# A change to a kernel

A Trainium2 kernel in raw Bass. Each change is traced through the code before it is run; then its result is given, and at the end why.

## The inputs

From the reference program:

~~~python
D_MODEL = 1024
BATCH = 1
SEQ = 1024
DEPTH = 2
HEAD_DIM = 64
Q_HEADS = 8
KV_HEADS = 2
GROUP = Q_HEADS // KV_HEADS
ATTN_WIDTH = Q_HEADS * HEAD_DIM
KV_WIDTH = KV_HEADS * HEAD_DIM
WINDOW = 128
BLOCK = 128
POOL_WIDTH = D_MODEL - ATTN_WIDTH
POOL_WINDOWS = (2, 4, 8, 16)
POOL_GROUPS = len(POOL_WINDOWS)
POOL_GC = POOL_WIDTH // POOL_GROUPS
EVEN_IN = ATTN_WIDTH + 2 * KV_WIDTH + ATTN_WIDTH + POOL_WIDTH + POOL_WIDTH
EVEN_MIX = ATTN_WIDTH + POOL_WIDTH
CONV_WIDTH = D_MODEL
CONV_K = 31
ODD_IN = 3 * CONV_WIDTH
EPS = 1e-6
NEG = -1e30
N_EVEN = (DEPTH + 1) // 2
N_ODD = DEPTH // 2
DEPTH_2 = 1
N_META = 16
D_MIX = D_MODEL
D_ATTN = D_MIX // 2
N_ATTN_HEADS = D_ATTN // HEAD_DIM
D_CONV = D_MIX - D_ATTN
N_CONV_GROUPS = D_CONV // HEAD_DIM
CONV_WIDTH_2 = 3
D_FF = 4 * D_MODEL
Q_BLOCK = 128
EPS_2 = 1e-5
NEG_INF = -1e30
D_IN_PROJ = 3 * D_ATTN + N_ATTN_HEADS + 3 * D_CONV
_drawn_inputs = setup_inputs
def setup_inputs(seed=0):
    out = dict(first_inputs(seed))
    for name, value in second_inputs(seed + 1).items():
        if name != "x":
            out[name + "_2"] = value
    return out
def setup_inputs(seed=0):
    import zlib
    import numpy as np
    out = dict(_drawn_inputs(seed))
    spreads = {}
    factors = {'a_sinks': 3.003,
     'c_ln_b': 3.596,
     'norm_mix_g_2': 3.249,
     'out_norm_g_2': 40.784,
     'norm_mlp_g_2': 12.432,
     'final_norm_g_2': 19.163}
    for name, (base, spread) in spreads.items():
        noise = np.random.default_rng([zlib.crc32(name.encode()), seed]).standard_normal(out[name].shape)
        drawn = base * np.exp(spread * noise) if base else spread * noise
        out[name] = __import__('jax').numpy.asarray(drawn.astype(out[name].dtype))
    for name, factor in factors.items():
        out[name] = (out[name] * factor).astype(out[name].dtype)
    return out
~~~

## The kernel

This version passes the check below. Parts that the changes do not touch are left out, as marked.

~~~python
from contextlib import ExitStack
import concourse.bass as bass
from concourse import mybir
ALU = mybir.AluOpType
ACT = mybir.ActivationFunctionType
AX = mybir.AxisListType
F32 = mybir.dt.float32
F32R = mybir.dt.float32r
BF16 = mybir.dt.bfloat16
I32 = mybir.dt.int32
P = 128
S = 1024
D = 1024
KD = D // P
NB = S // P
HALF = 512
HD = 64
HEADS = 8
GROUP = 4
# ... lines 20 to 25 stand in the diff
WINDOWS = (2, 4, 8, 16)
EPS_A, EPS_B = 1e-6, 1e-5
QK_SCALE = HD ** -0.5
C_IN0 = 0
C_OUT0 = C_IN0 + 18
C_IN1 = C_OUT0 + KD
C_OUT1 = C_IN1 + 3 * KD
C_IN2 = C_OUT1 + KD
C_OUT2 = C_IN2 + 25
C_MLP = C_OUT2 + KD
FG = 4
NG = DF // (FG * P)
C_END = C_MLP + 2 * NG * FG
Q0, K0, V0, U0, GB0, GA0 = 0, 4, 5, 6, 10, 14
USE0 = KD
USE_MLP = USE0 + C_MLP
SP_IN0, SP_OUT0, SP_IN1, SP_OUT1, SP_IN2, SP_MLP = range(6)
G_PRE0, G_POST0, G_PRE1, G_POST1, G_DWB, G_LNG, G_LNB, G_MIX, G_OUTN, G_MLP = range(10)
NGAIN = 10
N_PRE0, N_POST0, N_PRE1, N_LN, N_POST1, N_MIX, N_MLP = range(7)
NORM_EPS = (EPS_A, EPS_A, EPS_A, EPS_A, EPS_A, EPS_B, EPS_B)
class Signal:
# ... lines 48 to 50 left out
    def by(self, ins):
        self.n += 1
        ins.then_inc(self.sem, 1)
        return self.n
def pieces(lo, hi):
    while lo < hi:
        end = min(hi, (lo // HALF + 1) * HALF)
        yield lo, end
        lo = end
def build(nc, x, meta, weights, gains, taps, pool_w, pool_scale, conv_w, b_f, sinks, final_g, out):
    with ExitStack() as ctx:
        top = [-(-nc.sbuf_base // 64) * 64]
        def fixed(name, shape, dt=F32):
            t = nc.alloc_sbuf_tensor_at(name, shape, dt, offset=top[0])
            size = 2 if dt == BF16 else 4
            for n in shape[1:]:
                size *= n
            top[0] += -(-size // 32) * 32
            return t
        def at(name, shape, offset, dt=F32):
            return nc.alloc_sbuf_tensor_at(name, shape, dt, offset=offset)
# ... lines 72 to 85 stand in the diff
        MASKB = fixed("MASKB", [P, P], BF16)
        COLSEL = fixed("COLSEL", [P, 15])
        ROWSEL = fixed("ROWSEL", [8, 8, P])
        GAINS = fixed("GAINS", [P, NGAIN, KD])
        PSCALE = fixed("PSCALE", [P, 4])
        CONVW = fixed("CONVW", [P, 4, 3])
# ... lines 92 to 107 stand in the diff
        SSUM = at("SSUM", [P, S], area + 61440 + 8192)
        P0 = at("P0", [P, 18, S], area)
        PAD = [at(f"PAD{n}", [P, 16 + S], area + 65024 + 4160 * n) for n in range(2)]
        PW = at("PW", [P, 4, P], area + 73728)
        VT0 = at("VT0", [P, NB, P], o_xh)
        BIAS = at("BIAS", [P, HEADS, 2 * P], o_xh + 4096)
        YT0 = at("YT0", [P, 2, GROUP * HD], o_xh + 12288)
        SS0 = at("SS0", [P, 2, GROUP, 2 * P], o_xl)
        PT0 = at("PT0", [P, 2 * GROUP, P], o_xl + 8192)
        G1 = at("G1", [P, KD, TAPS - 1 + S], area)
# ... lines 118 to 124 stand in the diff
        K2 = at("K2", [P, 4, L], area)
        KL2 = at("KL2", [P, 4, L], area, F32R)
        CU = at("CU", [P, 4, L], area + 16640)
        Q2 = at("Q2", [P, 4, S], area + 33280)
        QL2 = at("QL2", [P, 4, S], area + 33280, F32R)
        VF = [at(f"VF{n}", [P, L], area + 49664 + 4160 * n) for n in range(2)]
        T2 = [at(f"T2_{n}", [P, L], area + 49664 + 4160 * n) for n in range(2)]
        CUMH = at("CUMH", [8, L], area + 57984, F32R)
# ... lines 133 to 140 stand in the diff
        KE = [[at(f"KE{r}{e}", [P, LP], o_m[r] + 4608 * e, F32R) for e in range(2)] for r in range(2)]
        QE = [[at(f"QE{r}{e}", [P, S], o_m[r] + 9216 + 4096 * e, F32R) for e in range(2)] for r in range(2)]
        o_s = (o_xh, o_xh + 12800)
        KK = [at(f"KK{e}", [P, LP], o_s[e], F32R) for e in range(2)]
        QQ = [at(f"QQ{e}", [P, S], o_s[e] + 4608, F32R) for e in range(2)]
        QM = [at(f"QM{e}", [P, S], o_s[e] + 8704, F32R) for e in range(2)]
# ... lines 147 to 153 stand in the diff
        CVL = at("CVL", [P, 4, L], area + 16640, F32R)
        XD = nc.dram_tensor("x_kept", (P, KD, S), F32, kind="Internal").ap()
        CUMD = nc.dram_tensor("cum_rows", (HEADS, 2, L), F32, kind="Internal").ap()
        AH = at("AH", [P, 2, FG, S], area, F32R)
        AL = at("AL", [P, 2, FG, S], area + 32768, F32R)
        TM = at("TM", [P, 2, S], area + 65536)
        GFIN = at("GFIN", [P, D], o_xh)
        OT = at("OT", [P, 2, D], o_xh + 4096)
        OSQ = at("OSQ", [P, D], o_xh + 12288)
        PS = ctx.enter_context(nc.psum_tensor("PS", [P, 8 * HALF], F32))
        def slot(n):
            return PS[:, (n % 2) * S:(n % 2 + 1) * S]
        def bank(b, n=1):
            return PS[:, b * HALF:(b + n) * HALF]
# ... lines 168 to 177 left out
        consts = sem("consts")
        psum_full = sem("psum_full")
        evacuated = sem("evacuated")
        x_hi = sem("x_hi")
# ... lines 182 to 270 left out
        I_C, I_B, I_F, I_V, I_K, I_Q = 0, 8, 12, 13, 17, 21
# ... lines 272 to 295 left out
        def _(sp):
# ... lines 297 to 302 left out
            def keep_x():
                sp.wait_ge(x_split, KD * (SP_IN2 + 1))
# ... lines 305 to 313 left out
            def extended(c):
# ... lines 315 to 320 left out
                for e in range(2):
                    own, first = slice(HD * e, HD * (e + 1)), HD * (1 - e)
                    sp.dma_start(KE[r][e][own, 0:L].bitcast(F32), KH2[own, :].bitcast(F32)).then_inc(ext_in[r], 16)
                    sp.dma_start(QE[r][e][own, :].bitcast(F32), QH2[own, :].bitcast(F32)).then_inc(ext_in[r], 16)
                    sp.dma_start(KE[r][e][first:first + 2, 0:L].bitcast(F32), CUMD[2 * c + e]).then_inc(ext_in[r], 16)
            def slots(h):
# ... lines 327 to 333 left out
                sp.dma_start(KK[e][own, 0:L].bitcast(F32), KH2[own, :].bitcast(F32)).then_inc(slot_in[e], 16)
                sp.dma_start(KK[e][other, 0:L].bitcast(F32), KL2[own, c, :].bitcast(F32)).then_inc(slot_in[e], 16)
# ... lines 336 to 349 left out
            for c in range(C_IN2 + 6):
                load(c)
            keep_x()
            for c in range(C_IN2 + 6, C_IN2 + I_F + 6):
                load(c)
            keep_cum()
            for c in range(C_IN2 + I_F + 6, C_OUT2):
# ... lines 357 to 372 left out
            sp.wait_ge(psum_full, USE_MLP + 4 + 12 * (NG - 1))
# ... lines 374 to 380 left out
        def _(pool):
            made = Signal(consts)
            def const(ins):
                pool.wait_ge(made.sem, made.by(ins))
            g = nc.gpsimd
            const(g.memset(IDENT[:], 0.0))
            const(g.affine_select(out=IDENT[:], in_=IDENT[:], compare_op=ALU.not_equal, fill=1.0, base=0,
                                  pattern=[[-1, P]], channel_multiplier=1))
            const(g.memset(COLSEL[:], 0.0))
            const(g.memset(COLSEL[:, 7:8], 1.0))
# ... lines 391 to 396 stand in the diff
            const(g.memset(GROUPS[0:HD, 0:HD], 1.0))
            const(g.memset(GROUPS[HD:P, HD:P], 1.0))
            const(g.tensor_copy(IDENTB[:], IDENT[:]))
            const(g.memset(MASKB[:], 0.0))
            const(g.affine_select(out=MASKB[:], in_=MASKB[:], compare_op=ALU.is_ge, fill=NEG, base=0,
                                  pattern=[[-1, P]], channel_multiplier=1))
            for t in range(16):
                const(g.memset(INVC[:, t:t + 1], 1.0 / (t + 1)))
            const(g.iota(DIST[:], pattern=[[8, 2 * P]], base=-8 * P, channel_multiplier=-8,
                         allow_small_or_imprecise_dtypes=True))
            const(g.affine_select(out=DIST[:], in_=DIST[:], compare_op=ALU.is_ge, fill=NEG, base=P,
                                  pattern=[[-1, 2 * P]], channel_multiplier=1))
            const(g.affine_select(out=DIST[:], in_=DIST[:], compare_op=ALU.is_ge, fill=NEG, base=-1,
                                  pattern=[[1, 2 * P]], channel_multiplier=-1))
            def split(c, u):
# ... lines 412 to 414 left out
                g.tensor_tensor(WL[:, u, :], WRAW[:, u, :], WH[:, u, :].bitcast(F32), ALU.subtract)\
                    .then_inc(w_ready, 1)
            freed = [USE0 + c + 1 for c in range(C_MLP)]
# ... lines 418 to 424 left out
            def init(ins):
                pool.wait_ge(inited.sem, inited.by(ins))
            def ones_and_zeros(t, e):
                first = HD * (1 - e)
                t = t[first:first + HD, :]
# ... lines 430 to 432 left out
            def init_extended(r):
                for e in range(2):
                    first = HD * (1 - e)
                    init(g.memset(KE[r][e][:, L:LP].bitcast(F32), 0.0))
                    init(g.memset(KE[r][e][first:first + HD, :].bitcast(F32), 1.0))
# ... lines 438 to 444 left out
            for c in range(C_END):
                if c >= 2:
                    pool.wait_ge(psum_full, freed[c - 2])
                split(c, c % 2)
                if c == C_IN2 + I_F + 1:
                    pool.wait_ge(x_kept, 32)
                    g.memset(VX[:, :, :, HD:2 * HD], 1.0).then_inc(vx_init, 1)
                    pool.wait_ge(vx_init, 1)
                    for n in range(2):
                        own = slice(HD * n, HD * (n + 1))
                        other = slice(HD * (1 - n), HD * (2 - n))
                        init(g.memset(HN[own, n, :], 1.0 / HD))
                        init(g.memset(HN[other, n, :], EPS_B / HD))
                if c == C_IN2 + I_K + 1:
# ... lines 459 to 461 left out
                if c == C_OUT2:
                    pool.wait_ge(psum_full, USE0 + C_OUT2)
# ... lines 464 to 470 left out
        def _(pe):
            full = Signal(psum_full)
            def transposes_in():
                pe.wait_ge(consts, 2)
                for k in range(KD):
                    if k >= 2:
                        pe.wait_ge(evacuated, k - 1)
                    for b in range(NB):
                        if k == 0:
                            pe.wait_ge(x_in[b], 16)
                        last = nc.tensor.transpose(slot(k)[:, b * P:(b + 1) * P],
                                                   XTOK[:, b, k * P:(k + 1) * P], IDENT[:])
                    full.by(last)
            def three(dst, wh, wl, xh, xl, first, last, cols=None):
                for n, (w, v) in enumerate(((wh, xh), (wh, xl), (wl, xh))):
                    for a, b in cols or ((0, HALF), (HALF, S)):
                        m = nc.tensor.matmul(dst[:, a:b], w, v[:, a:b], start=first and n == 0,
                                             stop=last and n == 2)
                return m
            def chunk(c, i, sp, meta_dst=None):
                u = c % 2
                use = USE0 + c
                n = 0 if i is None else i * 2
                pe.wait_ge(w_ready, n + (c + 1))
                pe.wait_ge(evacuated, n + (use - 1))
                for k in range(KD):
# ... lines 497 to 508 stand in the diff
                    norm(norm_n)
                    c, n = c + 2, n - 2
                with pe.Fori(0, n // 2) as i:
                    for u in range(2):
# ... lines 513 to 522 stand in the diff
                for b in range(NB):
                    m = nc.tensor.matmul(bank(6, 2)[:, b * P:(b + 1) * P], ROWSEL[:, b, :], RR[:],
                                         start=True, stop=True)
                m.then_inc(n_wide, 1)
            def block0():
                pe.wait_ge(evacuated, USE0 + V0 + 1)
# ... lines 529 to 531 left out
                pe.wait_ge(evacuated, USE0 + C_OUT0)
                pe.wait_ge(small_in, 16 * 6)
                for g in range(4):
# ... lines 535 to 537 left out
                    for h in range(2):
                        m = nc.tensor.matmul(slot(g)[:, h * HALF:(h + 1) * HALF], PW[:, g, :],
                                             P0[:, U0 + g, h * HALF:(h + 1) * HALF], start=True, stop=True)
# ... lines 541 to 543 left out
                def scores(t):
                    n, half = divmod(t, 2)
                    r = half * HD
# ... lines 547 to 549 left out
                    for j in range(GROUP):
                        m = nc.tensor.matmul(slot(t)[:, j * 2 * P + k0:(j + 1) * 2 * P],
                                             P0[r:r + HD, Q0 + j, n * P:(n + 1) * P],
                                             P0[r:r + HD, K0, (n - 1) * P + k0:(n + 1) * P],
# ... lines 554 to 634 left out
            def value_turn(n):
                c, g = divmod(n, 3)
                b = 6 + n % 2
                if g == 0:
                    pe.wait_ge(evacuated, USE0 + C_IN2 + I_V + c + 1)
# ... lines 640 to 647 left out
            def scores(n):
                h, half, tiles, width, first, last = unit2(n)
                r, e = (h // 2) % 2, h % 2
                if n == 0:
                    pe.wait_ge(evacuated, USE0 + C_OUT2)
# ... lines 653 to 657 left out
                for j, q0, a, w in tiles:
                    dst = bank((0, 1, 5)[n % 3])[:, a:a + w]
# ... lines 660 to 719 left out
            def out2(n, ks):
# ... lines 721 to 723 left out
                pe.wait_ge(evacuated, use - 1)
# ... lines 725 to 735 left out
                if ks[-1] == ORDER2[-1]:
                    m.then_inc(psum_full, 1)
            def mlp():
                def first_kind(c, use, g, i=None):
                    for j in range(FG):
# ... lines 741 to 745 left out
                        pe.wait_ge(evacuated, n_u + (uu - 1))
# ... lines 747 to 750 left out
                        m.then_inc(psum_full, 1)
                def second_kind(c, use, g, i=None):
                    gp = g % 2
                    for j in range(FG):
# ... lines 755 to 757 left out
                        for e in range(2):
                            uu = use + 2 * j + e
                            pe.wait_ge(evacuated, n_u + (uu - 1))
                            for k in range(FG):
                                pe.wait_ge(a_split, n_g + (FG * g + k + 1))
                                w0 = (e * FG + k) * P
                                m = three(slot(uu), WH[:, cc % 2, w0:w0 + P], WL[:, cc % 2, w0:w0 + P],
                                          AH[:, gp, k, :], AL[:, gp, k, :], k == 0, k == FG - 1)
                            m.then_inc(psum_full, 1)
# ... lines 767 to 778 left out
            def turn_out(use):
                for b in range(NB):
                    pe.wait_ge(evacuated, use)
                    if b >= 2:
                        pe.wait_ge(o_ready, b - 1)
                    for k in range(KD):
                        m = nc.tensor.transpose(slot(use + b)[:, k * P:(k + 1) * P], X[:, k, b * P:(b + 1) * P], IDENT[:])
# ... lines 786 to 793 left out
            norm(N_LN)
            dense(C_OUT1, KD, SP_OUT1)
            norm(N_POST1)
            meta_in2()
            pe.wait_ge(m_split, 1)
# ... lines 799 to 809 stand in the diff
                    for t in range(3):
# ... lines 811 to 820 stand in the diff
                if 1 <= n <= 2:
                    for i in range(4 * n - 4, 4 * n):
                        max_tile(0, i)
            max_turn(0)
            for i in range(NB):
# ... lines 826 to 833 left out
                out2(n, ORDER2)
            turn_out(mlp())
        @block.scalar
        def _(act):
# ... lines 838 to 848 stand in the diff
                if k >= 2:
                    act.wait_ge(sq_added, (KD - 1) * n + max(1, k - 2))
# ... lines 851 to 857 stand in the diff
                hi(SP_IN0, k, X[:, k, :], G_PRE0)
            for k in range(KD):
                square(N_PRE0, k, X[:, k, :])
            norm(N_PRE0)
            for c in range(8):
                act.wait_ge(evacuated, USE0 + GB0 + c + 1)
                g = P0[:, GB0 + c, :]
                nc.scalar.activation(g, g, ACT.Silu).then_inc(gate_done, 1)
            for t in range(UNITS0 + 1):
# ... lines 867 to 875 left out
                if t >= 1:
# ... lines 877 to 879 left out
                    if t <= 2:
                        for j in range(GROUP):
                            ins = nc.scalar.copy(PT0[:, 2 * j + 1, :], bank(4, 2)[:, (2 * j + 1) * P:(2 * j + 2) * P])
                    else:
                        ins = nc.scalar.copy(PT0[:].rearrange("p a b -> p (a b)"), bank(4, 2))
                    ins.then_inc(pt0_copied, 1)
# ... lines 886 to 890 left out
            def post(c, n_norm, sp, gain, between=None):
                for k in range(KD):
                    act.wait_ge(evacuated, USE0 + c + k + 1)
                    square(n_norm, k, Y[:, k, :])
                norm(n_norm)
                if between is not None:
                    between()
                for k in range(KD):
                    act.wait_ge(x_new, KD * (n_norm == N_POST1) + k + 1)
                    hi(sp, k, X[:, k, :], gain)
# ... lines 901 to 904 left out
            for c in range(KD):
                act.wait_ge(evacuated, USE0 + C_IN1 + 3 * c + 2)
                nc.scalar.activation(T1[0][:], T1[0][:], ACT.Sigmoid).then_inc(b_sig, 1)
                act.wait_ge(evacuated, USE0 + C_IN1 + 3 * c + 3)
# ... lines 909 to 913 left out
            for k in range(KD):
                act.wait_ge(cn_ready, k + 1)
                g = G1[:, k, TAPS - 1:]
                nc.scalar.activation(g, g, ACT.Silu, bias=GAINS[:, G_LNB, k:k + 1]).then_inc(cn_silu, 1)
# ... lines 918 to 922 left out
            act.wait_ge(evacuated, USE0 + C_OUT1 + 1)
            act.dma_start(XMT[:], meta).then_inc(meta_in, 16)
            def meta_rms():
                act.wait_ge(meta_in, 16)
                act.wait_ge(astep.sem, astep.by(nc.scalar.activation(XMS[:], XMT[:], ACT.Square,
                                                                    accum_out=SMALL[0:META, 72:73])))
                nc.scalar.activation(SMALL[0:META, 73:74], SMALL[0:META, 72:73], ACT.Sqrt, scale=1.0 / D,
# ... lines 930 to 936 stand in the diff
            for c in range(4):
                if c == 0:
                    act.wait_ge(step_b.sem, 4)
                nc.scalar.activation(Q2[:, c, :], CU[:, c, META:], ACT.Square).then_inc(yc_sq, 1)
            def value_taken(n):
# ... lines 942 to 945 left out
                if g < 2:
                    out = VX[:, 4 * g:4 * g + 4, c, :].rearrange("p a (b d) -> p a b d", b=3)[:, :, 0:3:2, :]
                    src = bank(6 + n % 2).rearrange("p (a b d) -> p a b d", a=4, b=2)
                else:
                    out = VX[0:META, NB, c, :].rearrange("p (b d) -> p b d", b=3)[:, 0:3:2, :]
                    src = bank(6 + n % 2)[0:META, 0:P].rearrange("p (b d) -> p b d", b=2)
                nc.scalar.activation(out, src, ACT.Copy).then_inc(v2_taken, 1)
            for c in range(4):
                act.wait_ge(yc_sum, c + 1)
                nc.scalar.activation(Q2[:, c, :], bank(6, 2), ACT.Sqrt, scale=1.0 / HD,
# ... lines 956 to 959 left out
                if c == 1:
                    act.wait_ge(f_in, 1)
                    z, e = T2[0][0:8, :], T2[1][0:8, :]
                    for f, s, b in ((ACT.Abs, 1.0, 0.0), (ACT.Exp, -1.0, 0.0), (ACT.Ln, 1.0, 1.0)):
                        ins = nc.scalar.activation(e, z if f == ACT.Abs else e, f, scale=s, bias=b)
                        if f == ACT.Ln:
                            ins.then_inc(f_log, 1)
                        else:
                            act.wait_ge(astep.sem, astep.by(ins))
                    act.wait_ge(z_ready, 1)
                    nc.scalar.activation(CUMH[:], z, ACT.Copy).then_inc(cum_hi, 1)
            for n in range(3, 12):
                value_taken(n)
            def keys_queries_hi(c):
# ... lines 974 to 977 left out
                else:
                    act.wait_ge(evacuated, USE0 + C_IN2 + I_K + 1)
                nc.scalar.activation(KH2[:], K2[:, c, :], ACT.Copy).then_inc(kq_hi, 1)
                if c == 0:
                    act.wait_ge(evacuated, USE0 + C_IN2 + I_Q + 1)
                nc.scalar.activation(QH2[:], Q2[:, c, :], ACT.Copy).then_inc(kq_hi, 1)
            def max_hi(h):
# ... lines 985 to 987 left out
                nc.scalar.activation(MXH[:], bank(6)[0:NB, 0:P], ACT.Copy).then_inc(m2_hi, 1)
            def weights_of(n):
# ... lines 990 to 993 left out
                nc.scalar.activation(PT2[n % 3][:, 0:width], bank((0, 1, 5)[n % 3])[:, 0:width], ACT.Exp,
                                     scale=QK_SCALE).then_inc(p2_ready, 1)
# ... lines 996 to 1000 left out
            def roots(c):
                act.wait_ge(hn_kept, 4 * (c + 1))
                nc.scalar.activation(K2[:, c, 0:S], K2[:, c, 0:S], ACT.Sqrt).then_inc(hn_root, 1)
            def heads_hi(c):
                act.wait_ge(y2_ready, c + 1)
                nc.scalar.activation(YH[:, c, 0:S], Q2[:, c, :], ACT.Copy).then_inc(y2_hi, 1)
            def conv_hi(c):
                act.wait_ge(yc_ready, c + 1)
                nc.scalar.activation(CVH[:, c, :], CU[:, c, META:], ACT.Copy).then_inc(cv_hi, 1)
            keys_queries_hi(0)
            act.wait_ge(evacuated, USE0 + C_OUT2)
# ... lines 1012 to 1032 left out
            act.wait_ge(evacuated, USE_MLP)
# ... lines 1034 to 1038 left out
            def hidden(g, use, i=None):
                for j in range(FG):
                    n_c, n_u = (0, 0) if i is None else (i * (2 * FG), i * 24)
                    act.wait_ge(evacuated, n_u + (use + j + 1))
                    nc.scalar.activation(TM[:, j % 2, :], TM[:, j % 2, :], ACT.Square).then_inc(a_sq, 1)
                    act.wait_ge(a_sq, n_c + (FG * g + j + 1))
                    nc.scalar.activation(AH[:, g % 2, j, :], TM[:, j % 2, :], ACT.Copy).then_inc(a_hi, 1)
# ... lines 1046 to 1050 left out
            for b in range(NB):
# ... lines 1052 to 1055 left out
                ins = nc.scalar.activation(OSQ[:], slot(USE_MLP + 3 * NG * FG + b), ACT.Square, accum_out=r)
                act.wait_ge(astep.sem, astep.by(ins))
                nc.scalar.activation(SMALL[:, 78 + b % 2:79 + b % 2], r, ACT.Sqrt, scale=1.0 / D,
                                     bias=EPS[:, 1:2]).then_inc(o_root, 1)
        v = nc.vector
        @block.vector
        def _(dve):
            def then(ins):
# ... lines 1064 to 1074 stand in the diff
                if k == 0:
                    return
                dve.wait_ge(squared, KD * n + k + 1)
                if k >= 2:
                    dve.wait_ge(sq_added, (KD - 1) * n + k - 1)
                v.tensor_tensor(ssum[:], sq[:, 0, :] if k == 1 else ssum[:], sq[:, k % 2, :],
                                ALU.add).then_inc(sq_added, 1)
            def norm(n):
                dve.wait_ge(n_root, n + 1)
                v.reciprocal(RR[:], RT[:]).then_inc(n_inv, 1)
                dve.wait_ge(n_wide, n + 1)
                v.tensor_copy(RB[:], bank(6, 2)).then_inc(n_rb, 1)
                dve.wait_ge(n_rb, n + 1)
            def take(c, dst, op=None):
                use = USE0 + c
                dve.wait_ge(psum_full, use + 1)
                if op is None:
                    v.tensor_tensor(dst, slot(use), RB[:], ALU.mult).then_inc(evacuated, 1)
                else:
                    v.tensor_copy(dst, slot(use)).then_inc(evacuated, 1)
                dve.wait_ge(evacuated, use + 1)
            for k in range(KD):
                dve.wait_ge(psum_full, k + 1)
                v.tensor_copy(X[:, k, :], slot(k)).then_inc(evacuated, 1)
# ... lines 1099 to 1104 left out
            with dve.Fori(0, U0 // 2 + 2) as i:
                for u in range(2):
                    use = USE0 + u
                    dve.wait_ge(psum_full, i * 2 + (use + 1))
                    v.tensor_tensor(P0[:, i * 2 + u, :], slot(use), RB[:], ALU.mult).then_inc(evacuated, 1)
            then(v.memset(PAD[0][:, 0:16], 0.0))
            then(v.memset(PAD[1][:, 0:16], 0.0))
            def windows(g):
                u = P0[:, U0 + g, :]
                then(v.tensor_copy(PAD[0][:, 16:], u))
                a = 0
                for lvl in range(g + 1):
                    sh = 1 << lvl
                    then(v.tensor_tensor(PAD[1 - a][:, 16:], PAD[a][:, 16:], PAD[a][:, 16 - sh:16 + S - sh], ALU.add))
                    a = 1 - a
                w = WINDOWS[g]
                then(v.tensor_tensor(PAD[a][:, 16:16 + w], PAD[a][:, 16:16 + w], INVC[:, 0:w], ALU.mult))
                then(v.tensor_tensor(P0[:, U0 + g, 0:w], PAD[a][:, 16:16 + w], P0[:, U0 + g, 0:w], ALU.subtract))
                v.scalar_tensor_tensor(out=P0[:, U0 + g, w:], in0=PAD[a][:, 16 + w:], scalar=1.0 / w,
# ... lines 1124 to 1130 stand in the diff
                v.tensor_tensor(P0[:, GB0 + c, :], slot(USE0 + GB0 + c), RB[:], ALU.mult).then_inc(evacuated, 1)
            for c in range(4):
                dve.wait_ge(psum_full, USE0 + GA0 + c + 1)
                v.tensor_tensor(P0[:, GA0 + c, :], slot(USE0 + GA0 + c), RB[:], ALU.mult).then_inc(evacuated, 1)
            dve.wait_ge(v0_turned, 1)
            v.tensor_copy(VT0[:].rearrange("p a b -> p (a b)"), bank(6, 2)).then_inc(v0_ready, 1)
            for h in range(HEADS):
                then(v.tensor_scalar(BIAS[:, h, :], DIST[:], 2.0 ** -(h + 1), None, ALU.mult))
            for g in range(4):
# ... lines 1140 to 1142 left out
                v.scalar_tensor_tensor(out=gb, in0=slot(g), scalar=PSCALE[:, g:g + 1], in1=gb, op0=ALU.mult,
                                       op1=ALU.mult).then_inc(pool_taken, 1)
            dve.wait_ge(pool_taken, 4)
            dve.wait_ge(gate_done, 8)
            def maxima0(t):
# ... lines 1148 to 1155 left out
                for j in range(GROUP):
                    ins = v.tensor_tensor_reduce(SS0[:, t % 2, j, k0:], slot(t)[:, j * 2 * P + k0:(j + 1) * 2 * P],
                                                 BIAS[:, half * GROUP + j, k0:], QK_SCALE, -3e38, ALU.add, ALU.max,
                                                 SMALL[:, 48 + j:49 + j])
                then(ins)
                sinks_ = SINKS[:, half * GROUP:(half + 1) * GROUP]
                then(v.tensor_tensor(mx, mx, sinks_, ALU.max))
                then(v.tensor_scalar(SMALL[:, 8 * (t % 2):8 * (t % 2) + 4], mx, -1.0, None, ALU.mult))
                v.tensor_tensor(SMALL[:, 32 + 4 * (t % 4):36 + 4 * (t % 4)], sinks_, mx,
                                ALU.subtract).then_inc(s0_max, 1)
            def output0(t):
# ... lines 1167 to 1177 left out
                for j in range(GROUP):
                    ins = v.tensor_scalar(YT0[:, t % 2, j * HD:(j + 1) * HD], bank(6)[:, j * HD:(j + 1) * HD],
                                          SMALL[:, 56 + j:57 + j], None, ALU.mult)
                ins.then_inc(yt0_ready, 1)
            def gate0(t):
# ... lines 1183 to 1185 left out
                v.tensor_tensor(ga, bank(7)[:, 0:2 * P].rearrange("p (a b) -> p a b", a=2), ga,
                                ALU.mult).then_inc(ya_ready, 1)
# ... lines 1188 to 1198 left out
            def post(c, n_norm, gain_post, sp, gain, between=None):
                for k in range(KD):
                    use = USE0 + c + k
                    dve.wait_ge(psum_full, use + 1)
                    v.tensor_copy(Y[:, k, :], slot(use)).then_inc(evacuated, 1)
# ... lines 1204 to 1223 left out
            def conv(c, first, end):
                acc = bank(6, 2)
                for j in range(first, end):
                    src, tap = G1[:, c, j:j + S], TAPW[:, c, j:j + 1]
# ... lines 1228 to 1235 left out
            for c in range(KD):
                w = C_IN1 + 3 * c
                take(w, G1[:, c, TAPS - 1:])
                if c >= 1:
                    conv(c - 1, 0, TAPS // 3)
                take(w + 1, T1[0][:])
# ... lines 1242 to 1244 left out
                then(v.tensor_tensor(G1[:, c, TAPS - 1:], G1[:, c, TAPS - 1:], T1[0][:], ALU.mult))
                take(w + 2, GATE[:, c, :])
# ... lines 1247 to 1251 left out
            then(v.tensor_scalar(MU[:], bank(4, 2), 1.0 / D, None, ALU.mult))
            for k in range(KD):
                g = G1[:, k, TAPS - 1:]
                v.tensor_tensor(g, g, MU[:], ALU.subtract).then_inc(cf_mid, 1)
# ... lines 1256 to 1260 left out
            for k in range(KD + 2):
                if k < KD:
# ... lines 1263 to 1265 left out
                    v.scalar_tensor_tensor(out=g, in0=g, scalar=GAINS[:, G_LNG, k:k + 1], in1=RB[:], op0=ALU.mult,
                                           op1=ALU.mult).then_inc(cn_ready, 1)
                if 1 <= k <= KD:
                    dve.wait_ge(cn_silu, k)
                    g = G1[:, k - 1, TAPS - 1:]
                    v.tensor_tensor(g, g, GATE[:, k - 1, :], ALU.mult).then_inc(y1_ready, 1)
                if k >= 2:
                    dve.wait_ge(y1_ready, k - 1)
                    lo(SP_OUT1, k - 2, G1[:, k - 2, TAPS - 1:])
            def meta_operand():
                dve.wait_ge(m_root, 1)
                r = SMALL[0:META, 74:75]
                then(v.reciprocal(r, SMALL[0:META, 73:74]))
# ... lines 1279 to 1303 stand in the diff
                for j in (1, 2):
                    then(v.scalar_tensor_tensor(out=t, in0=CU[:, c, META - 2 + j:L - 2 + j], scalar=CONVW[:, c, j:j + 1],
                                                in1=t, op0=ALU.mult, op1=ALU.add))
# ... lines 1307 to 1316 stand in the diff
                then(v.reciprocal(Q2[:, c, :], Q2[:, c, :]))
                v.scalar_tensor_tensor(out=CU[:, c, META:], in0=CU[:, c, META:], scalar=GAINS[:, G_OUTN, 4 + c:5 + c],
                                       in1=Q2[:, c, :], op0=ALU.mult, op1=ALU.mult).then_inc(yc_ready, 1)
                dve.wait_ge(yc_ready, c + 1)
            heads_conv(0)
            dve.wait_ge(f_log, 1)
            z, e = T2[0][0:8, :], T2[1][0:8, :]
            then(v.scalar_tensor_tensor(out=z, in0=z, scalar=0.0, in1=e, op0=ALU.min, op1=ALU.subtract))
            then(v.tensor_tensor_scan(e, z, z, 0.0, ALU.add, ALU.min))
            z_done = v.tensor_scalar(z, e, -1.0 / QK_SCALE, None, ALU.mult)
            z_done.then_inc(z_ready, 1)
            dve.wait_ge(cum_hi, 1)
            v.tensor_tensor(CUML[:], z, CUMH[:].bitcast(F32), ALU.subtract).then_inc(cum_lo, 1)
            for c in range(4):
                w = C_IN2 + I_V + c
                if c == 0:
# ... lines 1333 to 1346 stand in the diff
                dve.wait_ge(kq_hi, 2 * c + 2)
                v.tensor_tensor(QL2[:, c, :], Q2[:, c, :], QH2[:].bitcast(F32), ALU.subtract).then_inc(kq_lo, 1)
            def max_part(h, i):
                dve.wait_ge(m2_full, NB * h + i + 1)
                w = min(META + P * (i + 1), S)
                if i == 0:
                    if h >= 1:
                        dve.wait_ge(m2_turned, h)
                    then(v.tensor_reduce(SMALL[:, 28:29], bank(6)[:, w:w + META], AX.X, ALU.max))
                v.tensor_reduce(SMALL[:, 20 + i:21 + i], bank(6, 2)[:, 0:w], AX.X, ALU.max).then_inc(m2_part, 1)
                if i == NB - 1:
                    dve.wait_ge(m2_part, NB * (h + 1))
                    then(v.tensor_tensor(SMALL[:, 27:28], SMALL[:, 27:28], SMALL[:, 28:29], ALU.max))
                    v.tensor_scalar(SMALL[:, 32:40], SMALL[:, 20:28], -1.0, None, ALU.mult).then_inc(m2_neg, 1)
            def max_lo(h):
# ... lines 1362 to 1364 left out
                v.tensor_tensor(MXL[:], bank(6)[0:NB, 0:P], MXH[:].bitcast(F32), ALU.subtract).then_inc(m2_lo, 1)
            for c in range(4):
                take(C_IN2 + I_Q + c, Q2[:, c, :])
# ... lines 1368 to 1376 left out
            def output2(m):
                h, half = divmod(m, 2)
                c, e = divmod(h, 2)
                own = slice(HD * e, HD * (e + 1))
# ... lines 1381 to 1383 left out
                v.tensor_copy(Q2[own, c, half * HALF:(half + 1) * HALF], bank(2 + m % 2)[own, :]).then_inc(o2_taken, 1)
            def norms(m):
# ... lines 1386 to 1389 left out
                v.tensor_copy(K2[own, c, half * HALF:(half + 1) * HALF], bank(4)[own, :]).then_inc(hn_kept, 1)
            def inverse(c, q):
                dve.wait_ge(hn_root, c + 1)
                s = slice(q * 2 * P, (q + 1) * 2 * P)
                v.reciprocal(K2[:, c, s], K2[:, c, s]).then_inc(hn_inv, 1)
            def scaled(c):
                dve.wait_ge(hn_inv, 4 * (c + 1))
                dve.wait_ge(o2_taken, 4 * (c + 1))
                v.scalar_tensor_tensor(out=Q2[:, c, :], in0=Q2[:, c, :], scalar=GAINS[:, G_OUTN, c:c + 1],
                                       in1=K2[:, c, 0:S], op0=ALU.mult, op1=ALU.mult).then_inc(y2_ready, 1)
            def heads_lo(c):
                dve.wait_ge(y2_hi, c + 1)
                v.tensor_tensor(YL[:, c, :], Q2[:, c, :], YH[:, c, 0:S].bitcast(F32), ALU.subtract).then_inc(y2_split, 1)
            def conv_lo(c):
                dve.wait_ge(cv_hi, c + 1)
                v.tensor_tensor(CVL[:, c, META:], CU[:, c, META:], CVH[:, c, :].bitcast(F32),
                                ALU.subtract).then_inc(cv_split, 1)
# ... lines 1407 to 1435 left out
            for k in range(KD):
                use = USE0 + C_OUT2 + k
                dve.wait_ge(psum_full, use + 1)
                if k == 0:
                    dve.wait_ge(x_back, 32)
                v.tensor_tensor(X[:, k, :], X[:, k, :], slot(use), ALU.add).then_inc(evacuated, 1)
# ... lines 1442 to 1446 left out
            def hidden(g, use, i=None):
                n_c, n_u = (0, 0) if i is None else (i * (2 * FG), i * 24)
                def low(j):
                    dve.wait_ge(a_hi, n_c + (FG * g + j + 1))
                    v.tensor_tensor(AL[:, g % 2, j, :], TM[:, j % 2, :], AH[:, g % 2, j, :].bitcast(F32),
                                    ALU.subtract).then_inc(a_split, 1)
                for j in range(FG):
                    if g > 0 or j >= 2:
                        dve.wait_ge(a_split, n_c + (FG * g + j - 1))
                    dve.wait_ge(psum_full, n_u + (use + j + 1))
                    v.scalar_tensor_tensor(out=TM[:, j % 2, :], in0=slot(use + j), scalar=0.0, in1=RB[:], op0=ALU.max,
                                           op1=ALU.mult).then_inc(evacuated, 1)
# ... lines 1459 to 1461 left out
            def add_out(use, i=None):
                n_u = 0 if i is None else i * 24
                for e in range(KD):
                    dve.wait_ge(psum_full, n_u + (use + e + 1))
                    v.tensor_tensor(X[:, e, :], X[:, e, :], slot(use + e), ALU.add).then_inc(evacuated, 1)
# ... lines 1467 to 1477 left out
            for b in range(NB):
# ... lines 1479 to 1485 left out
                v.scalar_tensor_tensor(out=OT[:, b % 2, :], in0=slot(USE_MLP + 3 * NG * FG + b), scalar=r, in1=GFIN[:],
                                       op0=ALU.mult, op1=ALU.mult).then_inc(o_ready, 1)
# ... lines 1488 to 1540 left out
~~~

## The check

Each version is built for the chip and then run in the instruction-level simulator with its race detector on. The run must end, and the outputs must be finite and agree with the reference within bounds. A version can fail by a data race, a semaphore race, a deadlock, NaN or inf, wrong values, a read of memory that it has not written, or a refusal by the build. The simulator fills memory that was never written with NaN and refuses most reads of bytes that still belong to an earlier tile.

## Change 1, to the kernel above

~~~diff
--- before.py
+++ after.py
@@ -20,6 +20,7 @@
 META = 16
 L = META + S
 LP = 9 * P
+MA = (META + HALF) // 2
 DF = 4 * D
 TAPS = 31
 NEG = -1e30
@@ -72,14 +73,17 @@
         o_x = top[0]
         X = fixed("X", [P, KD, S])
         o_xh = top[0]
-        XH = fixed("XH", [P, KD, S], F32R)
-        o_xl = top[0]
-        XL = fixed("XL", [P, KD, S], F32R)
+        o_xl = o_xh + KD * S * 4
+        XH = at("XH", [P, KD, S], o_xh, F32R)
+        XL = at("XL", [P, KD, S], o_xl, F32R)
+        XHM = fixed("XHM", [P, KD, L], F32R)
+        XLM = fixed("XLM", [P, KD, L], F32R)
         WRAW = fixed("WRAW", [P, 2, D])
         WH = fixed("WH", [P, 2, D], F32R)
         WL = fixed("WL", [P, 2, D], F32R)
-        o_rb = top[0]
-        RB = fixed("RB", [P, S])
+        o_rb = top[0] + 4 * META
+        RBM = fixed("RBM", [P, L])
+        RB = RBM[:, META:]
         IDENT = fixed("IDENT", [P, P])
         GROUPS = fixed("GROUPS", [P, P])
         IDENTB = fixed("IDENTB", [P, P], BF16)
@@ -92,16 +96,14 @@
         BF = fixed("BF", [8, 1])
         SINKS = fixed("SINKS", [P, HEADS])
         EPS = fixed("EPS", [P, 2])
-        o_dist = top[0]
         DIST = fixed("DIST", [P, 2 * P])
-        XMH = at("XMH", [P, KD, META], o_dist, F32R)
-        XML = at("XML", [P, KD, META], o_dist + 512, F32R)
         INVC = fixed("INVC", [P, 16])
+        o_rt = top[0]
         RT = fixed("RT", [8, P])
         RR = fixed("RR", [8, P])
         SMALL = fixed("SMALL", [P, 96])
         area = top[0]
-        assert area + 76416 + 256 <= nc.sbuf_usable_end, (area, nc.sbuf_usable_end)
+        assert area + 75904 <= nc.sbuf_usable_end, (area, nc.sbuf_usable_end)
         XTOK = at("XTOK", [P, NB, D], area)
         Y = at("Y", [P, KD, S], area)
         SQ = at("SQ", [P, 2, S], area + 61440)
@@ -118,7 +120,7 @@
         GATE = at("GATE", [P, KD, S], area + 33728)
         T1 = [at(f"T1_{n}", [P, S], area + 66496 + 4096 * n) for n in range(2)]
         TAPW = at("TAPW", [P, KD, TAPS], area + 74688)
-        ONES = at("ONES", [P, P], area + 75680)
+        ONES = at("ONES", [P, P], o_xh + 65536)
         SQ1 = at("SQ1", [P, 2, S], o_xl + 16384)
         SSUM1 = at("SSUM1", [P, S], o_xl + 24576)
         MU = at("MU", [P, S], o_xl + 28672)
@@ -133,8 +135,8 @@
         CUML = at("CUML", [8, L], area + 53824, F32R)
         KH2 = at("KH2", [P, L], o_x + 27648, F32R)
         QH2 = at("QH2", [P, S], area + 49664, F32R)
-        MXH = at("MXH", [8, P], area + 75392, F32R)
-        MXL = at("MXL", [8, P], area + 75904, F32R)
+        MXH = at("MXH", [8, P], o_rt, F32R)
+        MXL = at("MXL", [8, P], o_rt + 512, F32R)
         XMT = at("XMT", [META, D], area + 40960)
         XMS = at("XMS", [META, D], area + 45056)
         o_m = (area + 57984, o_xh + 25600)
@@ -147,7 +149,7 @@
         VX = at("VX", [P, NB + 1, 4, 3 * HD], o_x)
         SQ2 = [at(f"SQ2_{n}", [P, HALF], o_xh + 43008 + 2048 * n) for n in range(2)]
         PT2 = [at(f"PT2_{n}", [P, HALF], o) for n, o in enumerate((o_xh + 47104, o_rb, o_rb + 2048))]
-        HN = at("HN", [P, 2, HD], area + 76416)
+        HN = at("HN", [P, 2, HD], area + 75392)
         YH = at("YH", [P, 4, L], area, F32R)
         YL = at("YL", [P, 4, S], area + 33280, F32R)
         CVH = at("CVH", [P, 4, S], o_xh + 49152, F32R)
@@ -391,6 +393,7 @@
             const(g.memset(ROWSEL[:], 0.0))
             const(g.affine_select(out=ROWSEL[:], in_=ROWSEL[:], compare_op=ALU.not_equal, fill=1.0, base=0,
                                   pattern=[[-1, 8], [0, P]], channel_multiplier=1))
+            const(g.memset(RBM[:, 0:META], 1.0))
             const(g.memset(EPS[:, 0:1], EPS_A))
             const(g.memset(EPS[:, 1:2], EPS_B))
             const(g.memset(GROUPS[:], 0.0))
@@ -497,12 +500,17 @@
                     pe.wait_ge(x_split, KD * sp + k + 1)
                     w = (WH[:, u, k * P:(k + 1) * P], WL[:, u, k * P:(k + 1) * P])
                     if meta_dst is not None:
-                        three(meta_dst, *w, XMH[:, k, :], XML[:, k, :], k == 0, k == KD - 1, ((0, META),))
-                    m = three(slot(use), *w, XH[:, k, :], XL[:, k, :], k == 0, k == KD - 1)
+                        three(meta_dst, *w, XHM[:, k, 0:MA], XLM[:, k, 0:MA], k == 0, k == KD - 1, ((0, MA),))
+                        m = three(slot(use), *w, XHM[:, k, META:], XLM[:, k, META:], k == 0, k == KD - 1,
+                                  ((MA - META, HALF), (HALF, S)))
+                    elif sp == SP_IN2:
+                        m = three(slot(use), *w, XHM[:, k, META:], XLM[:, k, META:], k == 0, k == KD - 1)
+                    else:
+                        m = three(slot(use), *w, XH[:, k, :], XL[:, k, :], k == 0, k == KD - 1)
                 m.then_inc(psum_full, 1)
             def dense(c, n, sp, meta=False, norm_n=None):
                 def one(c, i):
-                    chunk(c, i, sp, bank(4 + c % 2)[:, 0:META] if meta else None)
+                    chunk(c, i, sp, bank(4 + c % 2)[:, 0:MA] if meta else None)
                 if norm_n is not None:
                     one(c, None)
                     one(c + 1, None)
@@ -513,10 +521,10 @@
                         one(c + u, i)
             def norm(n):
                 src = SSUM1 if n == N_LN else SSUM
-                pe.wait_ge(consts, 6)
+                pe.wait_ge(consts, 7)
                 pe.wait_ge(sq_added, (KD - 1) * (n + 1))
                 for b in range(NB):
-                    m = nc.tensor.matmul(bank(4)[0:8, P:2 * P], COLSEL[:, 7 - b:15 - b], src[:, b * P:(b + 1) * P],
+                    m = nc.tensor.matmul(bank(6)[0:8, 0:P], COLSEL[:, 7 - b:15 - b], src[:, b * P:(b + 1) * P],
                                          start=b == 0, stop=b == NB - 1)
                 m.then_inc(n_sum, 1)
                 pe.wait_ge(n_inv, n + 1)
@@ -799,11 +807,11 @@
             dense(C_IN2 + I_C, 8, SP_IN2, meta=True, norm_n=N_MIX)
             dense(C_IN2 + I_B, 4, SP_IN2)
             heads_conv(0)
-            chunk(C_IN2 + I_F, None, SP_IN2, bank(4 + I_F % 2)[:, 0:META])
+            chunk(C_IN2 + I_F, None, SP_IN2, bank(4 + I_F % 2)[:, 0:MA])
             heads_conv(1)
             for n in range(4):
                 c = C_IN2 + I_V + n
-                chunk(c, None, SP_IN2, bank(4 + c % 2)[:, 0:META])
+                chunk(c, None, SP_IN2, bank(4 + c % 2)[:, 0:MA])
                 if n == 0:
                     heads_conv(2)
                 else:
@@ -811,10 +819,10 @@
                         value_turn(3 * (n - 1) + t)
                 if n == 1:
                     heads_conv(3)
-            chunk(C_IN2 + I_K, None, SP_IN2, bank(4 + (C_IN2 + I_K) % 2)[:, 0:META])
+            chunk(C_IN2 + I_K, None, SP_IN2, bank(4 + (C_IN2 + I_K) % 2)[:, 0:MA])
             for t in range(9, 12):
                 value_turn(t)
-            chunk(C_IN2 + I_K + 1, None, SP_IN2, bank(4 + (C_IN2 + I_K + 1) % 2)[:, 0:META])
+            chunk(C_IN2 + I_K + 1, None, SP_IN2, bank(4 + (C_IN2 + I_K + 1) % 2)[:, 0:MA])
             dense(C_IN2 + I_K + 2, 2, SP_IN2, meta=True)
             for n in range(4):
                 chunk(C_IN2 + I_Q + n, None, SP_IN2)
@@ -838,11 +846,12 @@
             for t, src in ((GAINS, gains), (PSCALE, pool_scale), (CONVW, conv_w), (BF, b_f),
                            (SINKS, sinks), (PW, pool_w)):
                 act.dma_start(t[:], src).then_inc(small_in, 16)
-            act.wait_ge(consts, 8)
+            act.wait_ge(consts, 9)
             act.wait_ge(small_in, 16 * 6)
             def hi(sp, k, src, gain=None):
                 scale = 1.0 if gain is None else GAINS[:, gain, k:k + 1]
-                nc.scalar.activation(XH[:, k, :], src, ACT.Copy, scale=scale).then_inc(x_hi, 1)
+                dst = XHM[:, k, META:] if sp == SP_IN2 else XH[:, k, :]
+                nc.scalar.activation(dst, src, ACT.Copy, scale=scale).then_inc(x_hi, 1)
             def square(n, k, src, sq=SQ):
                 if k == 0 and n > 0:
                     act.wait_ge(sq_added, (KD - 1) * n)
@@ -851,7 +860,7 @@
                 nc.scalar.activation(sq[:, k % 2, :], src, ACT.Square).then_inc(squared, 1)
             def norm(n):
                 act.wait_ge(n_sum, n + 1)
-                nc.scalar.activation(RT[:], bank(4)[0:8, P:2 * P], ACT.Sqrt, scale=1.0 / D,
+                nc.scalar.activation(RT[:], bank(6)[0:8, 0:P], ACT.Sqrt, scale=1.0 / D,
                                      bias=EPS[0:8, 0:1] if NORM_EPS[n] == EPS_A else EPS[0:8, 1:2]).then_inc(n_root, 1)
             for k in range(KD):
                 act.wait_ge(evacuated, k + 1)
@@ -930,7 +939,7 @@
                                      bias=EPS[0:META, 1:2]).then_inc(m_root, 1)
                 act.wait_ge(m_turned, 1)
                 for k in range(KD):
-                    ins = nc.scalar.activation(XMH[:, k, :], bank(5)[:, k * META:(k + 1) * META], ACT.Copy,
+                    ins = nc.scalar.activation(XHM[:, k, 0:META], bank(5)[:, k * META:(k + 1) * META], ACT.Copy,
                                                scale=GAINS[:, G_MIX, k:k + 1])
                 ins.then_inc(m_hi, 1)
             post(C_OUT1, N_POST1, SP_IN2, G_MIX, meta_rms)
@@ -1064,11 +1073,13 @@
                 dve.wait_ge(step.sem, step.by(ins))
             def lo(sp, k, src, gain=None):
                 dve.wait_ge(x_hi, KD * sp + k + 1)
-                h = XH[:, k, :].bitcast(F32)
+                h, l = XH[:, k, :].bitcast(F32), XL[:, k, :]
+                if sp == SP_IN2:
+                    h, l = XHM[:, k, META:].bitcast(F32), XLM[:, k, META:]
                 if gain is None:
-                    ins = v.tensor_tensor(XL[:, k, :], src, h, ALU.subtract)
+                    ins = v.tensor_tensor(l, src, h, ALU.subtract)
                 else:
-                    ins = v.scalar_tensor_tensor(out=XL[:, k, :], in0=src, scalar=GAINS[:, gain, k:k + 1], in1=h,
+                    ins = v.scalar_tensor_tensor(out=l, in0=src, scalar=GAINS[:, gain, k:k + 1], in1=h,
                                                  op0=ALU.mult, op1=ALU.subtract)
                 ins.then_inc(x_split, 1)
             def add_square(n, k, sq=SQ, ssum=SSUM):
@@ -1124,7 +1135,7 @@
                                        in1=P0[:, U0 + g, w:], op0=ALU.mult, op1=ALU.subtract).then_inc(pooled, 1)
                 dve.wait_ge(pooled, g + 1)
             dve.wait_ge(evacuated, USE0 + GB0)
-            dve.wait_ge(consts, 33)
+            dve.wait_ge(consts, 34)
             for c in range(4):
                 windows(c)
                 dve.wait_ge(psum_full, USE0 + GB0 + c + 1)
@@ -1279,25 +1290,23 @@
                 v.tensor_scalar(XMS[:], XMT[:], r, None, ALU.mult).then_inc(m_scaled, 1)
                 dve.wait_ge(m_hi, 1)
                 for k in range(KD):
-                    ins = v.scalar_tensor_tensor(out=XML[:, k, :], in0=bank(5)[:, k * META:(k + 1) * META],
-                                                 scalar=GAINS[:, G_MIX, k:k + 1], in1=XMH[:, k, :].bitcast(F32),
+                    ins = v.scalar_tensor_tensor(out=XLM[:, k, 0:META], in0=bank(5)[:, k * META:(k + 1) * META],
+                                                 scalar=GAINS[:, G_MIX, k:k + 1], in1=XHM[:, k, 0:META].bitcast(F32),
                                                  op0=ALU.mult, op1=ALU.subtract)
                 ins.then_inc(m_split, 1)
             post(C_OUT1, N_POST1, G_POST1, SP_IN2, G_MIX, meta_operand)
-            def take_meta(c, dst, factor=None, rows=P):
-                src = bank(4 + c % 2)[0:rows, 0:META]
-                dve.wait_ge(psum_full, USE0 + c + 1)
-                if factor is None:
-                    then(v.tensor_copy(dst, src))
-                else:
-                    then(v.tensor_tensor(dst, src, factor, ALU.mult))
+            def take_long(c, dst, rows=P):
+                use = USE0 + c
+                dve.wait_ge(psum_full, use + 1)
+                then(v.tensor_tensor(dst[:, 0:MA], bank(4 + c % 2)[0:rows, 0:MA], RBM[0:rows, 0:MA], ALU.mult))
+                v.tensor_tensor(dst[:, MA:], slot(use)[0:rows, MA - META:], RBM[0:rows, MA:],
+                                ALU.mult).then_inc(evacuated, 1)
+                dve.wait_ge(evacuated, use + 1)
             for c in range(4):
                 w = C_IN2 + I_C + 2 * c
-                take_meta(w, T2[0][:, 0:META])
-                take(w, T2[0][:, META:])
-                take_meta(w + 1, CU[:, c, 0:META], T2[0][:, 0:META])
-                take(w + 1, CU[:, c, META:])
-                then(v.tensor_tensor(CU[:, c, META:], CU[:, c, META:], T2[0][:, META:], ALU.mult))
+                take_long(w, T2[0][:])
+                take_long(w + 1, CU[:, c, :])
+                then(v.tensor_tensor(CU[:, c, :], CU[:, c, :], T2[0][:], ALU.mult))
             for c in range(4):
                 t, b = T2[0][:, 0:S], T2[1][:, 0:S]
                 then(v.tensor_scalar(t, CU[:, c, META - 2:L - 2], CONVW[:, c, 0:1], None, ALU.mult))
@@ -1307,10 +1316,7 @@
                 take(C_IN2 + I_B + c, b)
                 dve.wait_ge(step_b.sem, step_b.by(v.tensor_tensor(CU[:, c, META:], t, b, ALU.mult)))
             w = C_IN2 + I_F
-            take_meta(w, T2[0][0:8, 0:META], rows=8)
-            dve.wait_ge(psum_full, USE0 + w + 1)
-            v.tensor_tensor(T2[0][0:8, META:], slot(USE0 + w)[0:8, :], RB[0:8, :], ALU.mult).then_inc(evacuated, 1)
-            dve.wait_ge(evacuated, USE0 + w + 1)
+            take_long(w, T2[0][0:8, :], 8)
             v.tensor_scalar(T2[0][0:8, :], T2[0][0:8, :], BF[:], None, ALU.add).then_inc(f_in, 1)
             def heads_conv(c):
                 dve.wait_ge(yc_root, c + 1)
@@ -1333,14 +1339,12 @@
                     dve.wait_ge(cum_kept, 32)
                 elif c >= 2:
                     dve.wait_ge(v2_turned, 3 * (c - 1))
-                take_meta(w, VF[c % 2][:, 0:META])
-                take(w, VF[c % 2][:, META:])
+                take_long(w, VF[c % 2][:])
                 if c < 3:
                     heads_conv(c + 1)
             for c in range(4):
                 w = C_IN2 + I_K + c
-                take_meta(w, K2[:, c, 0:META])
-                take(w, K2[:, c, META:])
+                take_long(w, K2[:, c, :])
             def keys_queries_lo(c):
                 dve.wait_ge(kq_hi, 2 * c + 1)
                 v.tensor_tensor(KL2[:, c, :], K2[:, c, :], KH2[:].bitcast(F32), ALU.subtract).then_inc(kq_lo, 1)
~~~

### Trace

1. Diff inventory.
- Constants: `MA = (16+512)//2` = 264.
- Layout: XH and XL become tensors placed by hand at `o_xh` and `o_xh+32768`. XHM and XLM [P,8,1040] are allocated over them. RBM [P,1040] replaces RB, with `RB = RBM[:, META:]` and `o_rb` moved by 64. XMH and XML are dropped, and `o_rt` is named.
- Moves: ONES to `o_xh+65536`, MXH/MXL onto RT/RR, HN to `area+75392`. The assert now asks for 75904.
- Pool: one memset of RBM[:, 0:16].
- PE: meta chunks write `bank(4 + c % 2)[:, 0:264]` and slot columns 248:1024. The norm sum goes to bank 6, and the `consts` wait is 7.
- ACT: `consts` 9, `hi` writes XHM for SP_IN2, norm reads bank 6, meta operand goes to XHM[:, k, 0:16].
- DVE: `lo` writes XLM, `consts` 34, `take_long` replaces `take_meta` plus `take`.

2. Space, in bytes. X 32768, XHM+XLM 2·33280 = 66560, WRAW/WH/WL 24576, RBM 4160: 128064. IDENT, GROUPS, IDENTB, MASKB add 1536; COLSEL 64; ROWSEL 4096; GAINS 320; PSCALE 32; CONVW 64; BF, SINKS, EPS 96; DIST 1024; INVC 64; RT+RR 1024; SMALL 384. That puts `area` at base+136768, and with 75904 the end is base+212672. The usable size of about 208 KiB is 212992, so 320 bytes remain for an aligned base. The old sum was base+212352, so growth is 320. The base value is not printed. The three moves out of the tail save 768 bytes, without which the growth would be 1088. Thin, but it fits unless the base takes more than 320.

3. Constant counts. IDENT 1,2; COLSEL 3,4; ROWSEL 5,6; RBM 7; EPS 8,9; GROUPS 10,11,12; IDENTB 13; MASKB 14,15; INVC 16..31; DIST 32,33,34. PE needs ROWSEL (6) and waits 7. ACT needs EPS (9) and waits 9. DVE needs DIST (34) and waits 34. The same DVE wait orders its later reads of RBM[:, 0:16].

4. Do the two matmul groups cover everything once? `three(meta_dst, ..., XHM[:, k, 0:MA], ..., ((0, MA),))` gives long columns 0..263. The second uses `XHM[:, k, META:]` with (248,512),(512,1024), long columns 264..527 and 528..1039. Each output stays in one bank: 264, 264 and 512 columns. Each range gets `start` at k=0, n=0, and each is the only group in its bank, so no `first_mm` clears another's bits (the Trainium skill, PSUM page).

5. `take_long`: dst[:, 0:264] from bank 4/5 times RBM[:, 0:264]; dst[:, 264:1040] is 776 columns from slot[:, 248:1024], also 776. Each instruction has one PSUM input, and the output is fp32 in SBUF. The meta columns multiply by 1.0, right because XMS was already scaled by the meta row factor. For I_F, rows 0:8 appear on dst, both sources and RBM.

6. Can PE overwrite bank 4/5 too early? C_IN2 = 58, use 66. Chunk 60 (use 68) waits `evacuated >= 67`, which chunk 58's (use 66) second instruction supplies, after `then` has completed the bank-4 read. Chunk 61 waits 68, given after chunk 59's bank 5. In the Fori, i·2 tracks the same. Last meta chunk c = 58+20 = 78, use 86, waits 85, met once chunk 76 is taken. The two banks alternate by parity safely.

7. Bank 5 holds meta transposes in columns 0:128 before chunk 59. ACT reads them (`m_hi`), DVE waits `m_hi`, reads and increments `m_split`, and PE waits `m_split` before the dense call. Ordered.

8. The norm sum in bank 6. The old place, bank 4 columns 128:256, would now be hit at N_MIX, since chunks 58 and 59 precede `norm(norm_n)`; bank 4 holds chunk 58's columns 0:264 there. In bank 6: the sum completes, ACT reads it, DVE inverts it (`n_inv`), and only then does PE write `bank(6, 2)`. Earlier users of bank 6:
- N_POST0: DVE's `output0` reads precede its `add_square` in program order, and PE waits `sq_added`.
- N_PRE1, N_POST1, N_MIX: the previous RB copy is closed by `dve.wait_ge(n_rb, n + 1)` before the next squares are added.
- N_LN: conv's accumulator is in bank 6, but squares use the centred G1, behind all convs and `cf_mid`; PE waits for 28 `sq_added`.
- N_MLP: head maxima and `max_hi` feed the weights, out2 and X, whose squares gate the sum.
After N_MIX, `heads_conv(0)` writes bank 6 only after data derived from RB. No overlap is found in the printed lines.

9. XHM over XH and XL. XHM[k] starts at 4160k, so it cuts across XH and the first 512 bytes of XL. In `post(C_OUT1, ...)` ACT waits every `evacuated, USE0 + c + k + 1` before `norm`, `between` and `hi`, so all PE reads for SP_OUT1 are finished. DVE itself evacuated all eight before `meta_operand` and `lo`. Correct that size: XHM ends at 33280 and XL starts at 32768, so 512 bytes is the figure. Meta columns (0:16) and sequence columns (16:) are disjoint, written under the XHM and XLM names that PE reads, gated by `m_split` and `x_split`.

10. After the input chunks, KE/QE row 1, SQ2, PT2[0] and CVH reuse this space; VX reuses X, behind `x_kept` 32. The last chunk reads XHM and XLM for every k, as it formerly read XH and XL for every k. CVH ends at o_xh+65536, inside the old span. The printed Pool code waits `psum_full, USE0 + C_OUT2`; the waits for `slots` are left out. Nothing is newly exposed at the start of the region, and only ONES uses the tail.

11. ONES occupies o_xh+65536..66048, inside XLM[7] (62400..66560). Its uses belong to the layer norm sum; XLM is written after C_OUT1 evacuation, so it may be overwritten. Its writer is in left-out lines, but before SP_IN2 no other printed buffer touches these bytes.

12. HN at area+75392..75904. KE/QE row 0 ends at 57984+17408 = 75392, touching without overlap. TAPW reaches 75680 and PW 75776, both dead: Pool writes HN after `x_kept` 32, which follows `x_split` of SP_IN2, past the convolution and block 0. TM ends at 73728.

13. MXH on RT, MXL on RR: 8 partitions, 512 bytes each, exact fits. N_MIX's RT read ends at `n_inv`, its RR read at `n_wide`; MXH is written behind later PE maxima. At N_MLP, ACT writes RT after `n_sum`, which follows PE's waits for the DMAs that read MXH. DVE's MXH read precedes its squares. RR is written after `n_root`. Closed.

14. PT2[1] and PT2[2] follow `o_rb`, which is top+64, so the ones in RBM[:, 0:16] survive, and both end exactly at RBM's end. `RB[:]` slices an existing view, as `slot(k)[:, ...]` does.

15. Weighing. No race, miscount or uncovered column follows from the printed lines. The leftover risks are the 320-byte space margin (a build refusal) and bank 6 users in hidden lines. The riskiest new access is the norm sum into bank 6, closed by `pe.wait_ge(sq_added, (KD - 1) * (n + 1))`. The forecast is that this version passes.

Verdict before the run: it passes the check (chance of passing: 84 in 100).

### Result

The version passed the check. It also gave the right result on a Trainium2 chip.

## Why change 1 passed

A near version read memory that it had not written, or went out of bounds:

~~~text
RuntimeError: Attempt to read data for sbuf tensor RBM_57 (id: 14) accessed memory that's potentially conflicting with
  - RB_58 (line 72, 
~~~

From that version to this one:

~~~diff
--- before.py
+++ after.py
@@ -84,5 +84,5 @@
         o_rb = top[0] + 4 * META
         RBM = fixed("RBM", [P, L])
-        RB = at("RB", [P, S], o_rb)
+        RB = RBM[:, META:]
         IDENT = fixed("IDENT", [P, P])
         GROUPS = fixed("GROUPS", [P, P])
@@ -99,4 +99,5 @@
         DIST = fixed("DIST", [P, 2 * P])
         INVC = fixed("INVC", [P, 16])
+        o_rt = top[0]
         RT = fixed("RT", [8, P])
         RR = fixed("RR", [8, P])
@@ -135,6 +136,6 @@
         KH2 = at("KH2", [P, L], o_x + 27648, F32R)
         QH2 = at("QH2", [P, S], area + 49664, F32R)
-        MXH = at("MXH", [8, P], area + 75392, F32R)
-        MXL = at("MXL", [8, P], o_xh + 66048, F32R)
+        MXH = at("MXH", [8, P], o_rt, F32R)
+        MXL = at("MXL", [8, P], o_rt + 512, F32R)
         XMT = at("XMT", [META, D], area + 40960)
         XMS = at("XMS", [META, D], area + 45056)
@@ -149,5 +150,5 @@
         SQ2 = [at(f"SQ2_{n}", [P, HALF], o_xh + 43008 + 2048 * n) for n in range(2)]
         PT2 = [at(f"PT2_{n}", [P, HALF], o) for n, o in enumerate((o_xh + 47104, o_rb, o_rb + 2048))]
-        HN = at("HN", [P, 2, HD], o_xh + 65536)
+        HN = at("HN", [P, 2, HD], area + 75392)
         YH = at("YH", [P, 4, L], area, F32R)
         YL = at("YL", [P, 4, S], area + 33280, F32R)
~~~

The riskiest place is the row factor, written under one name and read under another. `norm` does `v.tensor_copy(RB[:], bank(6, 2))`, while the new `take_long` multiplies by `RBM[0:rows, 0:MA]` and `RBM[0:rows, MA:]`. `RB = RBM[:, META:]` makes both one tensor, so the 1024 factors land in RBM's columns 16 to 1039, and `g.memset(RBM[:, 0:META], 1.0)` fills the first 16, ordered for DVE by `consts` 34.

The near version had `RB = at("RB", [P, S], o_rb)`: the same bytes as a second tensor. The rule comes from the message and the stated check: most reads under one tensor's name are refused while the bytes belong to another's later write. The message names RBM as read and RB as the conflict; the read is likely the first `take_long`. On those bytes alone the values would be the same on a chip (not run).

A second protection is HN at `area + 75392`. The near version had it at `o_xh + 65536`, inside `XLM[:, 7, :]` (62400 to 66560). Pool writes HN just after split `C_IN2 + I_F + 1`, while PE has later SP_IN2 chunks to read from XLM. That would likely be a race; no run shows it, since the near version's message is the RBM one.

The trace in hindsight. The forecast was right. Steps 14 and 2 have a slip that does not change the verdict. Step 14 says that PT2[1] and PT2[2] both end at RBM's end; only PT2[2] does, and PT2[1] ends 2048 bytes before it. Step 2 takes the old end and the 768 bytes saved from the old assert, but the old HN at `area + 76416` is 512 bytes long and ended at area+76928, 256 bytes past the assert's sum, so the moves save 1024 bytes and the real end grew by 64. Steps 3 and 5 close the ones in RBM and the column split, and step 12 closes HN's new place. Step 14 notes that `RB` is a view of RBM but only as legal slicing; it never says that, with `RB` a separate tensor over those bytes, the read under RBM would be refused, which is what the near version's run shows. The recount agrees: `area` at base+136768, end base+212672, growth 320 between the two sums that the asserts state, `consts` 7, 9 and 34, last meta chunk 78 with wait 85. The pass settles the open doubts about the base and the 320-byte margin, and shows no fault found from bank 6. Steps 8, 10 and 11 rested partly on left-out lines.

To carry over. When a buffer is widened and its old name kept for part of it, check that the old name is a slice of the new tensor and not a second tensor at the same offset, wherever one name is written and the other read. Check too that nothing placed in the widened buffers' tail is written while they are still read.
